# A change to a kernel

A Trainium2 kernel in Tile. Each change is traced through the code before it is run; then its result is given, and at the end why.

## The inputs

From the reference program:

~~~python
D_MODEL = 1024
BATCH = 1
SEQ = 256
DEPTH = 2
CONV_CH = D_MODEL // 2
CONV_WIDTH = 31
SB_HEADS = 8
SB_HEAD_DIM = 64
SB_WIDTH = SB_HEADS * SB_HEAD_DIM
Q_BLOCK = 128
EV_IN = 2 * CONV_CH + 3 * SB_WIDTH
EV_OUT_IN = CONV_CH + SB_WIDTH
LRU_WIDTH = D_MODEL
LRU_BLOCKS = 8
LRU_BLOCK_SIZE = LRU_WIDTH // LRU_BLOCKS
LRU_CONV_WIDTH = 4
LRU_C = 8.0
N_GROUPS = 4
EXPERTS_PER_GROUP = 4
N_EXPERTS = N_GROUPS * EXPERTS_PER_GROUP
TOP_K = 2
GROUP_SCORE_K = 2
D_FF_EXPERT = 512
MOE_BLOCK = 128
N_EVEN = (DEPTH + 1) // 2
N_ODD = DEPTH // 2
EPS = 1e-6
GRID_W = 64
CTX_LEN = 256
HEAD_DIM = 64
BLOCK = 128
WINDOW = 128
A_HEADS = 4
A_KV_HEADS = 2
B_HEADS = 4
B_KV_HEADS = 2
C_HEADS = 8
C_Q_RANK = 256
C_KV_RANK = 128
C_NOPE_DIM = 64
C_ROPE_DIM = 32
C_V_DIM = 64
D_MIX = (A_HEADS + B_HEADS) * HEAD_DIM + C_HEADS * C_V_DIM
D_FF = 4 * D_MODEL
ROPE_THETA = 10000.0
NORM_EPS = 1e-6
NEG_INF = -1e30
DEEPNORM_ALPHA = (2 * DEPTH) ** 0.25
DEEPNORM_BETA = (8 * DEPTH) ** -0.25
def setup_inputs(seed=0):
    out = dict(first_inputs(seed))
    for name, value in second_inputs(seed + 1).items():
        if name != "x":
            out[name + "_2"] = value
    return out
def setup_inputs(seed=0):
    import zlib
    import numpy as np
    out = dict(_drawn_inputs(seed))
    spreads = {}
    factors = {'ev_dw_b': 3.266,
     'ev_ln_g': 3.429,
     'ev_ln_b': 5.492,
     'ev_q_g': 2.865,
     'ev_k_g': 4.342,
     'od_conv_b': 2.675,
     'od_rg_b': 8.0,
     'od_ig_b': 4.665,
     'ctx_2': 6.501,
     'c_ctx_2': 2.748,
     'b_mod_2': 7.107,
     'sink_a_2': 64.0,
     'q_norm_b_2': 8.0,
     'k_norm_b_2': 8.0,
     'mla_q_norm_2': 8.0,
     'mla_kv_norm_2': 8.0,
     'w_uq_2': 5.377,
     'w_uk_2': 5.838}
    for name, (base, spread) in spreads.items():
        noise = np.random.default_rng([zlib.crc32(name.encode()), seed]).standard_normal(out[name].shape)
        drawn = base * np.exp(spread * noise) if base else spread * noise
        out[name] = __import__('jax').numpy.asarray(drawn.astype(out[name].dtype))
    for name, factor in factors.items():
        out[name] = (out[name] * factor).astype(out[name].dtype)
    return out
~~~

## The kernel

This version passes the check below. Parts that the changes do not touch are left out, as marked.

~~~python
import math
from contextlib import ExitStack, contextmanager
import numpy as np
import concourse.bacc as bacc
import concourse.bass as bass
import concourse.tile as tile
from concourse import mybir
from concourse.bass_utils import run_bass_kernel_spmd
F32 = mybir.dt.float32
F32R = mybir.dt.float32r
BF16 = mybir.dt.bfloat16
I32 = mybir.dt.int32
AF = mybir.ActivationFunctionType
OP = mybir.AluOpType
AX = mybir.AxisListType
PSUM = bass.MemoryType.PSUM
# ... lines 17 to 23 stand in the diff
BIG = 1e30
def _t8(v):
    v = np.asarray(v)
    return np.ascontiguousarray(v.reshape(-1, 128).T)
def _strips(w):
    w = np.asarray(w)
    k, n = w.shape
    return w.reshape(k // 128, 128, n // 128, 128).transpose(2, 1, 0, 3)
def _consts():
    c = {}
    i = np.arange(128)
    c["ident"] = np.eye(128)
# ... lines 36 to 51 left out
    def tab(rd):
# ... lines 53 to 57 left out
        a = np.concatenate([row[:, None] * inv, col[:, None] * inv], axis=-1).astype(np.float32)
# ... lines 59 to 75 left out
    c["iota"] = np.tile(i[None, :], (128, 1)).astype(np.float32)
    c["lower"] = np.tile((i[None, :4] < i[:4, None]).reshape(1, 16), (128, 8))
    b1 = ("tri_incl", "tri_strict", "sb_mask", "selr", "iota", "lower")
    b2 = ("wm01", "wm10", "rot64", "rot32", "cos64", "sin64", "cos32", "sin32")
# ... lines 80 to 83 left out
def _params(a):
# ... lines 85 to 87 left out
    def rows(v):
        return np.tile(np.asarray(v).reshape(1, -1), (128, 1))
# ... lines 90 to 126 left out
def prep(a):
    a = {k: np.asarray(v) for k, v in a.items()}
    r = {}
    r["xT"] = a["x"][0].T.reshape(8, 128, S).transpose(1, 0, 2)
    r["cT"] = a["ctx_2"][0].T.reshape(8, 128, S).transpose(1, 0, 2)
    for i, g in enumerate(_consts()):
        r[f"cst{i}"] = np.concatenate([v for _, v in g], 1)
    r["pv"] = np.concatenate([v for _, v in _params(a)], 1)
    r["mod_w"] = a["mod_w"]
    r["w_mod2"] = a["w_mod_2"]
    ev = a["ev_in_w"][0]
    r["ev_in"] = _strips(ev[:, :2048])
    r["ev_v"] = ev[:, 2048:].reshape(4, 2, 128, 512).transpose(0, 2, 1, 3)
    r["ev_out"] = _strips(a["ev_out_w"][0]).reshape(8, 128, 2, 4, 128).transpose(2, 0, 1, 3, 4)
    r["od_in"] = _strips(a["od_in_w"][0])
    r["od_gate"] = np.stack([a["od_rg_w"][0], a["od_ig_w"][0]]).transpose(2, 0, 1, 3)
    r["od_out"] = _strips(a["od_out_w"][0])
    r["w1"], r["w3"], r["w2"] = a["ex_w1"], a["ex_w3"], a["ex_w2"]
    hp = [0, 2, 1, 3]
    def heads(w, n, order):
        return np.concatenate([w[..., h * n:(h + 1) * n] for h in order], -1)
    wi, vi, kr, uq, wo = [], [], [], [], []
    for l in range(2):
        w = a["w_in_2"][l]
        o = np.cumsum([0, 256, 128, 128, 256, 128, 128, 256, 128, 32])
        aq, ak, av, bq, bk, bv, cq, ckv, ckr = [w[:, o[i]:o[i + 1]] for i in range(9)]
        wi.append(_strips(np.concatenate([heads(aq, 64, hp), ak, heads(bq, 64, hp), bk, cq, ckv], 1)))
        vi.append(np.concatenate([av, bv], 1).reshape(2, 4, 128, 256).transpose(0, 2, 1, 3))
        kr.append(np.tile(ckr.reshape(8, 128, 1, 32), (1, 1, 4, 1)).transpose(1, 0, 2, 3).reshape(128, 1024))
        u = a["w_uq_2"][l].reshape(256, 8, 96)
        un = u[:, :, :64].reshape(256, 512)
        ur = u[:, :, 64:].reshape(256, 256)
        uq.append(_strips(np.concatenate([un, ur], 1)))
        q = a["w_out_2"][l]
        q = np.concatenate([q[64 * h:64 * h + 64] for h in (0, 2, 1, 3, 4, 6, 5, 7)] + [q[512:]], 0)
        wo.append(_strips(q))
    r["wi2"], r["vi2"], r["kr2"] = np.stack(wi), np.stack(vi), np.stack(kr)
    r["uq2"], r["wo2"] = np.stack(uq).transpose(0, 2, 1, 3, 4), np.stack(wo)
    r["ukv2"] = np.concatenate([a["w_uk_2"], a["w_uv_2"]], 2)
    r["fc1"] = np.stack([_strips(a["w_fc1_2"][l]) for l in range(2)])
    r["fc2"] = np.stack([np.stack([_strips(a["w_fc2_2"][l][1024 * q:1024 * q + 1024]) for q in range(4)])
                         for l in range(2)])
    return {k: np.ascontiguousarray(v) for k, v in r.items()}
def body(tc, A, out, co, po):
    nc = tc.nc
    V, G, T, SC, SY = nc.vector, nc.gpsimd, nc.tensor, nc.scalar, nc.sync
    RW = "tile"
    RAW, HL = 6, 3
    with ExitStack() as ctx:
        keep = ctx.enter_context(tc.tile_pool(name="keep", bufs=1))
        wp = ctx.enter_context(tc.tile_pool(name="wp", bufs=1))
        sm = ctx.enter_context(tc.tile_pool(name="sm", bufs=1))
        pools = []
        @contextmanager
        def phase(name, psum=True):
            with ExitStack() as st:
                a = st.enter_context(tc.tile_pool(name=name, bufs=1, reuse_waits=RW))
                b = st.enter_context(tc.tile_pool(name=name + "_p", bufs=1, space=PSUM, reuse_waits=RW)) if psum else pools[-1][1]
# ... lines 185 to 187 left out
        def ps(tag="L"):
            return pools[-1][1].tile([128, 512], F32, tag=tag, bufs=banks[tag], name="ps" + tag)
        banks = {}
        def U(dt=F32, name="u", bufs=1, pool=None):
            return (pool or pools[-1][0]).tile([128, 512], dt, tag=name, bufs=bufs, name=name)
        def K1(name, bufs=2, pool=None):
            return (pool or pools[-1][0]).tile([128, S], F32, tag=name, bufs=bufs, name=name)
        class Act:
            def __init__(self, n, w=S, dt=F32, name="a", bufs=None, pool=None):
                self.w, self.per = w, 512 // w
                m = -(-n // self.per)
                self.t = [U(dt, name, bufs or m, pool) for _ in range(m)]
            def __call__(self, k, a=0, b=None):
                o = (k % self.per) * self.w
                return self.t[k // self.per][:, o + a:o + (self.w if b is None else b)]
        po, npo = po
        pv = keep.tile([128, npo], F32, name="pv")
        xT = keep.tile([128, 8, S], F32, name="xT")
        cT = keep.tile([128, 8, S], F32, name="cT")
        SY.dma_start(out=pv, in_=A["pv"])
        ctile = {}
        def consts(i):
            if i:
                t = keep.tile([128, max(co[1][1], co[2][1])], F32, tag="cst", bufs=1, name="cst")
            else:
                t = keep.tile([128, co[0][1]], F32, name="cst0")
            SY.dma_start(out=t[:, :co[i][1]], in_=A[f"cst{i}"])
            for n, (o, w) in co[i][0].items():
                ctile[n] = (t, o, w)
        def C(n, a=None, b=None):
            t, o, w = ctile[n]
            return t[:, o + (a or 0):o + (w if b is None else b)]
        def Pv(n, a=None, b=None):
            o, w = po[n]
            return pv[:, o + (a or 0):o + (w if b is None else b)]
        ones = keep.tile([128, 128], F32, name="ones")
        V.memset(ones, 1.0)
        epst = keep.tile([128, 2], F32, name="epst")
# ... lines 226 to 230 left out
        nosync = mybir.DependencyInfo(mybir.DependencyClass.NoSync, mybir.DependencyReason.DATA)
        table = {"set": None, "load": None, "users": []}
        def tables(want):
            if table["set"] != want:
                before = table["users"] or [table["load"]] * bool(table["load"])
                ld = SC.preload_act_table_set(want).ins
                for u in before:
                    tc.add_manual_dep(ld, u, nosync, reason="table order")
                table.update(set=want, load=ld.name, users=[])
        def func(o, i, f, **kw):
            tables(sets[f])
            r = SC.activation(o, i, f, **kw).ins
            if table["load"]:
                tc.add_manual_dep(r, table["load"], nosync, reason="table order")
            table["users"].append(r.name)
        def new_block():
# ... lines 247 to 254 stand in the diff
                t = wp.tile([128, 1024], F32, tag="raw", bufs=RAW, name="raw")
            dst = t[:, :w] if sh is None else t[:, :w].rearrange("p (a b) -> p a b", a=sh)
            SY.dma_start(out=dst, in_=src)
            return t
        def sub(eng, o, a, hi):
            eng.tensor_sub(o, a, hi)
        def split_w(raw, pool=0, w=1024):
            turn[2] += 1
            q, b = (more[0], XH) if more and turn[2] % (HL + XH) >= HL else (wp, HL)
            hi = q.tile([128, 1024], F32R, tag="wh", bufs=b, name="wh")
            lo = q.tile([128, 1024], F32R, tag="wl", bufs=b, name="wl")
            SC.copy(hi[:, :w], raw[:, :w])
            turn[0] += pool
            g = turn[0] >= 10
            turn[0] %= 10
            sub(G if g else V, lo[:, :w], raw[:, :w], hi[:, :w].bitcast(F32))
            return hi, lo
        def split(hi, lo, src, eng=None):
            SC.copy(hi, src)
            sub(eng or V, lo, src, hi.bitcast(F32))
        def mm3(o, wh, wl, xh, xl, start, stop):
            T.matmul(o, lhsT=wh, rhs=xh, start=start, stop=False)
            T.matmul(o, lhsT=wl, rhs=xh, start=False, stop=False)
            T.matmul(o, lhsT=wh, rhs=xl, start=False, stop=stop)
        def linear(src, xh, xl, o, pool=0, nk=8, segs=None):
            wh, wl = split_w(load(src, nk, nk * 128), pool, nk * 128)
            for g in segs or [None]:
                og, ag = (o, ()) if g is None else (o[:, g[0]:g[1]], g)
                for k in range(nk):
                    c = slice(k * 128, k * 128 + 128)
                    mm3(og, wh[:, c], wl[:, c], xh(k, *ag), xl(k, *ag), k == 0, k == nk - 1)
        def cond_cols(parts, name):
            t = keep.tile([128, len(parts), 8], F32, name=name)
            for i, c in enumerate(parts):
                func(t[:, i, :], Pv(c), AF.Silu)
            w = 32 // len(parts)
            z = keep.tile([128, 8, 32], F32, name=name + "r")
# ... lines 292 to 294 left out
        def mod_steps(wsrc, l, g, cols, dst, bias, after=None):
# ... lines 296 to 341 left out
        def fill(n, anyway=False):
            if "M" not in banks and "ab" not in banks and not anyway:
                return
            for _ in range(min(n, len(queue))):
                queue.pop(0)[1]()
        def later(name, steps):
            queue.extend((name, f) for f in steps)
        def need(*names):
            last = max([i + 1 for i, q in enumerate(queue) if q[0] in names], default=0)
            fill(last)
# ... lines 352 to 354 left out
        def colsum(src, nk, w=S):
            if nk < 4:
                o = ps("X")
                for k in range(nk):
                    T.matmul(o[:, :w], lhsT=ones, rhs=src(k), start=k == 0, stop=k == nk - 1)
                return o[:, :w]
            p = ps("X")
            for k in range(nk):
                c = 32 * (k % 4)
                T.matmul(p[c:c + 32, :w], lhsT=ones[:, 0:32], rhs=src(k), start=k < 4, stop=k >= nk - 4)
            e = U(name="cs", bufs=2)
            SC.copy(e[:, :w], p[:, :w])
            o = ps("X")
            T.matmul(o[:, :w], lhsT=C("sum4"), rhs=e[:, :w], start=True, stop=True)
            return o[:, :w]
        def rstd_of(dst, o, n, ep=0):
            w = dst.shape[1]
            ev = EPS / ALPHA ** 2 if ep else EPS
            func(dst, o, AF.Ln, scale=1.0 / n, bias=epst[:, ep:ep + 1])
            func(dst, dst, AF.Exp, scale=-0.5)
            t = U(name="nr", bufs=2)[:, :w]
            SC.activation(t, dst, AF.Square)
# ... lines 377 to 384 stand in the diff
                else:
                    V.tensor_mul(sq(k), x[:, k, :], x[:, k, :])
            o = colsum(sq, 8)
            rs = K1("rs")
            rstd_of(rs, o, D)
            return rs
        modT = [keep.tile([128, 6, 1, 8], F32, name=f"modT{l}") for l in range(2)]
        gain = [keep.tile([128, 2, 8], F32, name=f"gain{l}") for l in range(2)]
        def mod1(l, g):
            def after():
                if g in (1, 4):
                    n = "mix_g" if g == 1 else "ffn_g"
                    V.scalar_tensor_tensor(gain[l][:, g // 3, :], modT[l][:, g, 0, :], 1.0, Pv(f"{n}{l}"),
                                           op0=OP.add, op1=OP.mult)
            return mod_steps(A["mod_w"], l, g, cond1, modT[l][:, g], Pv(f"mod_b{l}"), after)
        def m1(l, g):
            return modT[l][:, g, 0, :]
        def norm_split(x, l, hh, hl):
            rs = rms_of(x)
            sh = m1(l, 0)
            for k in range(8):
                t = K1("nt", 3)
                V.scalar_tensor_tensor(t, x[:, k, :], gain[l][:, 0, k:k + 1], rs, op0=OP.mult, op1=OP.mult)
                SC.activation(hh(k), t, AF.Identity, bias=sh[:, k:k + 1])
                V.scalar_tensor_tensor(hl(k), t, sh[:, k:k + 1], hh(k).bitcast(F32), op0=OP.add, op1=OP.subtract)
        def even_mixer():
            hh, hl = Act(8, S, F32R, "hh"), Act(8, S, F32R, "hl")
            norm_split(xT, 0, hh, hl)
            w = Pv("dw_w").rearrange("p (a b) -> p a b", a=4)
            NP = 1
            u, cv = Act(4, name="u"), Act(4, name="cv")
            def conv(s, eng):
                SC.activation(cv(s), u(s), AF.Identity, scale=w[:, s, 30:31], bias=Pv("dw_b")[:, s:s + 1])
                for t in range(1, 31):
                    if eng is G:
                        p = K1("cp")
                        G.tensor_mul(p[:, t:], u(s, 0, S - t), w[:, s, 30 - t:31 - t].to_broadcast([128, S - t]))
# ... lines 422 to 438 left out
            for j in range(4):
                wh, wl = split_w(load(A["ev_v"][j], 2))
                for i in range(2):
                    kc = 2 * j + i
# ... lines 443 to 453 left out
            def heads(j):
                for d, base, gn in ((q, 8, "q_g"), (k, 12, "k_g")):
                    o = ps()
                    linear(A["ev_in"][base + j], hh, hl, o[:, :S])
                    sq = K1("sqh")
                    SC.activation(sq, o[:, :S], AF.Square)
                    SC.copy(d(j), o[:, :S])
                    o2 = ps("X")
                    T.matmul(o2[:, :S], lhsT=C("blk64"), rhs=sq, start=True, stop=True)
                    rs = K1("rs")
# ... lines 464 to 466 left out
            def attention(j):
                oo = ps("O")
                wts = []
                for i in range(2):
# ... lines 471 to 474 left out
                    zz, ab = U(name="zz", bufs=4)[:, :384], U(name="ab", bufs=3)[:, :384]
# ... lines 476 to 508 left out
            for s in range(NP, 4):
# ... lines 510 to 513 left out
            sq = Act(4, name="sq4")
            for s in range(4):
                V.scalar_tensor_tensor(cv(s), o, -1.0 / 512, cv(s), op0=OP.mult, op1=OP.add)
                SC.activation(sq(s), cv(s), AF.Square)
            o = colsum(sq, 4)
            rs = K1("rs")
            rstd_of(rs, o, 512)
            for s in range(4):
                V.tensor_mul(cv(s), cv(s), rs)
            for s in range(4):
                func(cv(s), cv(s), AF.Silu, scale=Pv("ln_g")[:, s:s + 1], bias=Pv("ln_b")[:, s:s + 1])
            for s in range(4):
                split(ch(s), cl(s), cv(s))
            fill(4)
            out_half(0, ch, cl)
        def out_half(h, ch, cl):
            for n in range(8):
                o = ps()
                linear(A["ev_out"][h, n], lambda k: ch(4 * h + k), lambda k: cl(4 * h + k), o[:, :S], nk=4)
                V.scalar_tensor_tensor(xT[:, n, :], o[:, :S], m1(0, 2)[:, n:n + 1], xT[:, n, :], op0=OP.mult, op1=OP.add)
        def out_proj(src, ch, cl, l):
            need(("a", l, 2))
            for n in range(8):
                o = ps()
                linear(src[n], ch, cl, o[:, :S])
                V.scalar_tensor_tensor(xT[:, n, :], o[:, :S], m1(l, 2)[:, n:n + 1], xT[:, n, :], op0=OP.mult, op1=OP.add)
# ... lines 540 to 547 stand in the diff
            V.tensor_copy(rw32[:, :, 0:16], Pv("rw").rearrange("p (a b) -> p a b", a=8))
        def b2(n, dt=F32):
            return pools[-1][0].tile([128, 2, n], dt, tag=f"rt{n}_{dt}", bufs=8, name="rt")
        def router(xg, rs, sh):
            o = ps("X")
            for k in range(8):
                c = 32 * (k % 4)
                T.matmul(o[c:c + 32, :S], lhsT=rw32[:, k, :], rhs=xg(k), start=k < 4, stop=k >= 4)
            for k in range(8):
                c = 32 * (k % 4)
# ... lines 558 to 564 stand in the diff
                T.matmul(o2[:, 16 * m:16 * m + 16], lhsT=b, rhs=C("selr"), start=True, stop=False)
                T.matmul(o2[:, 16 * m:16 * m + 16], lhsT=e[:, m * 128:(m + 1) * 128], rhs=C("selr"), start=False, stop=True)
            sc = b2(16)
            func(sc, o2[:, 0:32].rearrange("p (m e) -> p m e", m=2), AF.Exp, scale=-1.0)
            V.tensor_scalar(sc, sc, 1.0, None, op0=OP.add)
            V.reciprocal(sc, sc)
            bi = b2(16)
            V.tensor_tensor(bi, sc, Pv("rb").unsqueeze(1).to_broadcast([128, 2, 16]), OP.add)
            f = lambda t: t.rearrange("p m g -> p (m g)")
            two = lambda t: t.rearrange("p m (g a) -> p (m g) a", a=2)
            def rank(v, n):
                t = pools[-1][0].tile([128, n, 2, 4], F32, tag=f"rk{n}", bufs=2, name="rk")
                g = n // 4
                me = v.rearrange("p (g a) -> p g a", a=4).unsqueeze(3).to_broadcast([128, g, 4, 4])
                ot = v.rearrange("p (g a) -> p g a", a=4).unsqueeze(2).to_broadcast([128, g, 4, 4])
                w = lambda i: t[:, :, i, :].rearrange("p (g a) b -> p g a b", a=4)
                V.tensor_tensor(w(1), ot, me, OP.is_equal)
                V.tensor_tensor(w(0), ot, me, OP.is_gt)
                V.tensor_tensor(w(1), w(1), C("lower", 0, 4 * n).rearrange("p (g a b) -> p g a b", a=4, b=4), OP.mult)
                r = pools[-1][0].tile([128, n], F32, tag=f"rr{n}", bufs=2, name="rr")
                V.tensor_reduce(r, t.rearrange("p n i b -> p n (i b)"), axis=AX.X, op=OP.add)
                return r
            h = rank(f(bi), 32)
            mk = b2(16)
            V.tensor_scalar(f(mk), h, 2.0, None, op0=OP.is_lt)
            tp = b2(16)
            V.tensor_tensor(tp, bi, mk, OP.mult)
            gs = b2(4)
            V.tensor_reduce(f(gs), f(tp).rearrange("p (g a) -> p g a", a=4), axis=AX.X, op=OP.add)
            sg = rank(f(gs), 8)
# ... lines 595 to 644 stand in the diff
                            first = True
# ... lines 646 to 667 stand in the diff
                    oy = [ps("Y"), ps("Y")]
                    for k in range(4):
                        for h in range(2):
# ... lines 671 to 693 stand in the diff
            th = [[U(F32R, "th", 4) for _ in range(2)] for _ in range(2)]
            tl = [[U(F32R, "tl", 4) for _ in range(2)] for _ in range(2)]
            for m in range(2):
                for h in range(2):
                    o = ps("Y")
# ... lines 699 to 813 stand in the diff
        def lam_setup():
            lam = Pv("lam")
            e, t, z2, cl = [sm.tile([128, 8], F32, tag="lam", bufs=4, name="lam") for _ in range(4)]
            SC.activation(e, lam, AF.Abs)
            func(e, e, AF.Exp, scale=-1.0)
            V.tensor_scalar(t, e, 2.0, None, op0=OP.add)
            V.reciprocal(t, t)
            V.tensor_mul(e, e, t)
            V.tensor_mul(z2, e, e)
            V.memset(t, 1.0 / 15)
            for q in (13, 11, 9, 7, 5, 3, 1):
# ... lines 825 to 830 left out
        def odd_mixer():
            assert not any(q[0] in (("a", 1, 0), ("a", 1, 1)) for q in queue)
            hh, hl = Act(8, S, F32R, "hh"), Act(8, S, F32R, "hl")
            norm_split(xT, 1, hh, hl)
            xc, r, ix, u = Act(8, name="xc"), Act(8, name="r"), Act(8, name="ix"), Act(8, name="uu")
            y = Act(8, name="sq")
            w = Pv("cv_w").rearrange("p (a b) -> p a b", a=8)
            gw = [[U(name="gw", bufs=4) for _ in range(2)] for _ in range(2)]
            for q in range(2):
                for h in range(2):
                    SY.dma_start(out=gw[q][h].rearrange("p (a b) -> p a b", a=4), in_=A["od_gate"][:, q, 4 * h:4 * h + 4])
            for s in range(8):
                o = ps()
                linear(A["od_in"][8 + s], hh, hl, o[:, :S])
# ... lines 845 to 887 left out
        def modulate(l, g, hh, hl, s, bp, ks=range(8)):
            a, b = s * S, s * S + S
            for k in ks:
                t = K1("hm", 2, bp)
                sc, sh = mod2T[l][:, g + 1, s, k:k + 1], mod2T[l][:, g, s, k:k + 1]
# ... lines 893 to 901 left out
        def whole_norm(l, nm, s, then=None):
            x = src2[s]
            o = colsum(lambda k: x[:, k, :], 8)
            sq = Act(8, name="sq")
# ... lines 906 to 909 left out
            rs = K1("rs")
# ... lines 911 to 918 left out
        def layer_norm(l, nm, s, then=None):
# ... lines 920 to 930 left out
                o = ps("X")
# ... lines 932 to 935 left out
            def after(k):
# ... lines 937 to 942 left out
                sq = st["sq"]
# ... lines 944 to 956 left out
                if k == 7:
                    o2, e = total(st["p"])
                    o3 = ps("X")
# ... lines 960 to 986 left out
            o = ps("X")
# ... lines 988 to 992 left out
        def head_norm(d, o, gname, n):
            sq = U(name="nr", bufs=2)
            SC.activation(sq[:, :n], o[:, :n], AF.Square)
            o2 = ps("X")
            T.matmul(o2[:, :n], lhsT=C("blk64"), rhs=sq[:, :n], start=True, stop=True)
            rs = U(name="rsn", bufs=2)
# ... lines 999 to 1010 left out
                        o = ps("S")
# ... lines 1012 to 1033 left out
                        o2 = ps("T")
# ... lines 1035 to 1045 left out
        def mixer2(l, bp, hs):
# ... lines 1047 to 1055 left out
            first = [(), (2, 0), (2, 0, 1)][0]
# ... lines 1057 to 1100 left out
                def f(i, q0, k0, o):
                    r = slice(64 * i, 64 * i + 64)
                    mm3(o, q[j][0][r, q0:q0 + 128], q[j][1][r, q0:q0 + 128], kk[0][r, k0:512], kk[1][r, k0:512], True, True)
                return f
            def low_q():
                cq, sq = [], []
# ... lines 1107 to 1114 left out
                rs = U(name="rsn", bufs=2)
# ... lines 1116 to 1122 left out
            def low_k():
                o = lin(8, 512)
                t, sq = [U(name="tm", bufs=3) for _ in range(2)]
# ... lines 1126 to 1128 left out
                rs = U(name="rsn", bufs=2)
# ... lines 1130 to 1149 left out
            if l == 0:
# ... lines 1151 to 1161 left out
                kc = rotary_k()
            else:
# ... lines 1164 to 1171 left out
                kc = rotary_k()
# ... lines 1173 to 1189 left out
            for jr in range(2):
# ... lines 1191 to 1195 left out
                for j in (2 * jr, 2 * jr + 1):
                    kk = kc[2 * (j % 2):2 * (j % 2) + 2]
# ... lines 1198 to 1210 left out
                    def f(i, q0, k0, o, kk=kk, qc=qc):
                        T.matmul(o, lhsT=qc[i][0:96, q0:q0 + 128], rhs=kk[i][0:96, k0:512], start=True, stop=True)
# ... lines 1213 to 1242 left out
        def mlp2(l, hh, hl, bp):
# ... lines 1244 to 1246 left out
            for q in range(4):
# ... lines 1248 to 1253 left out
                gs = [(U(F32R, "gh", 16), U(F32R, "gl", 8) if n < 4 else U(F32R, "o", 8, bp)) for n in range(8)]
# ... lines 1255 to 1291 left out
        with tc.tile_pool(name="wx", bufs=1) as wx:
            more.append(wx)
            with phase("ev"):
                banks.clear(); banks.update(L=3, X=1, Z=2, O=1, M=1)
                first = mod1(0, 0) + mod1(0, 1)
# ... lines 1297 to 1326 left out
        with ExitStack() as st:
            bp = st.enter_context(tc.tile_pool(name="b2", bufs=1, reuse_waits=RW))
# ... lines 1329 to 1349 left out
~~~

## The check

Each version is built for the chip and then run in the instruction-level simulator with its race detector on. The run must end, and the outputs must be finite and agree with the reference within bounds. A version can fail by a data race, a semaphore race, a deadlock, NaN or inf, wrong values, a read of memory that it has not written, or a refusal by the build. The simulator fills memory that was never written with NaN and refuses most reads of bytes that still belong to an earlier tile. Tile gives a tile its slot at its first write; tiles of one tag take their slots in the order in which the code first writes them, while other ready work may be reordered; a deadlock over slots is found when the kernel is built.

## Change 1, to the kernel above

~~~diff
--- before.py
+++ after.py
@@ -17,7 +17,9 @@
 S = 256
 D = 1024
 NE = 16
-CAP = 128
+PASSES = [[0], [1], [2, 3], [4, 5], [6, 7], [8, 9, 10, 11], [12, 13, 14, 15]]
+GROUPS = [[0, 1], [2, 3], [4, 5, 6]]
+CAPS = [128 // len(p) for p in PASSES for _ in p]
 ALPHA = 4.0 ** 0.25
 EPS = 1e-6
 NEG = -1e30
@@ -247,8 +249,15 @@
             t = sm.tile([128, 1], F32, tag="pin", bufs=2, name="pin")
             table.update(load=SC.copy(t, xT[:, 0, 0:1]).ins.name, users=[])
         turn, more, XR, XH = [0, -1, -1], [], 5, 1
+        deep = [None]
         def load(src, sh=None, w=1024):
             turn[1] += 1
+            if deep[0]:
+                pool, tag, n = deep[0][turn[1] % len(deep[0])]
+                t = pool.tile([128, 1024], F32 if tag == "raw" else F32R, tag=tag, bufs=n, name=tag)
+                t = t if tag == "raw" else t.bitcast(F32)
+                d = SY.dma_start(out=t[:, :w] if sh is None else t[:, :w].rearrange("p (a b) -> p a b", a=sh), in_=src)
+                return t, d.ins.name
             if more and turn[1] % (RAW + XR) >= RAW:
                 t = more[0].tile([128, 1024], F32, tag="raw", bufs=XR, name="raw")
             else:
@@ -377,8 +386,8 @@
             V.scalar_tensor_tensor(t, o, n * ev, t, op0=OP.add, op1=OP.mult)
             V.tensor_scalar(t, t, -0.5 / n, 1.5, op0=OP.mult, op1=OP.add)
             V.tensor_mul(dst, dst, t)
-        def rms_of(x, name="sq", bufs=None):
-            sq = Act(8, name=name, bufs=bufs)
+        def rms_of(x, sq=None):
+            sq = sq or Act(8, name="sq")
             for k in range(8):
                 if k % 2:
                     SC.activation(sq(k), x[:, k, :], AF.Square)
@@ -540,8 +549,13 @@
         tris = keep.tile([128, 128], BF16, name="tris")
         oneb = keep.tile([128, 128], BF16, name="oneb")
         rw32 = keep.tile([128, 8, 32], F32, name="rw32")
-        XB = 7
+        rooms = keep.tile([128, 5, 4], F32, name="rooms")
+        landed = mybir.DependencyInfo(mybir.DependencyClass.Sync, mybir.DependencyReason.DATA)
         def moe_setup():
+            V.memset(rooms, 0.0)
+            for n in (1, 2, 4):
+                for i in range(n):
+                    V.memset(rooms[128 // n * i:128 // n * (i + 1), n, i:i + 1], 1.0)
             V.memset(oneb, 1.0)
             V.tensor_copy(tris, C("tri_strict"))
             V.memset(rw32, 0.0)
@@ -558,7 +572,7 @@
                 T.matmul(o[c:c + 32, S:S + 1], lhsT=rw32[:, k, :], rhs=sh[:, k:k + 1], start=k < 4, stop=k >= 4)
             b = pools[-1][0].tile([128, 128], F32, tag="shb", bufs=1, name="shb")
             SC.copy(b, o[:, S:S + 1].to_broadcast([128, 128]))
-            e = K1("lg")
+            e = K1("lg", 1)
             V.tensor_mul(e, o[:, :S], rs)
             o2 = ps("X")
             for m in range(2):
@@ -595,50 +609,82 @@
             V.tensor_scalar(sg, sg, 0.0, None, op0=OP.is_equal)
             V.tensor_tensor(f(mk).rearrange("p (g a) -> p g a", a=4), f(mk).rearrange("p (g a) -> p g a", a=4),
                             sg.unsqueeze(2).to_broadcast([128, 8, 4]), OP.mult)
-            mp, mb = b2(8), b2(8, BF16)
-            V.tensor_tensor(f(mp), two(mk)[:, :, 0], two(mk)[:, :, 1], OP.max)
-            V.tensor_copy(mb, mp)
+            mb = b2(16, BF16)
+            V.tensor_copy(mb, mk)
             o3 = ps("X")
-            T.matmul(o3[:, 0:8], lhsT=tris, rhs=mb[:, 0, :], start=True, stop=True)
-            T.matmul(o3[:, 8:16], lhsT=tris, rhs=mb[:, 1, :], start=True, stop=False)
-            T.matmul(o3[:, 8:16], lhsT=oneb, rhs=mb[:, 0, :], start=False, stop=True)
-            T.matmul(o3[:, 16:24], lhsT=oneb, rhs=mb[:, 0, :], start=True, stop=False)
-            T.matmul(o3[:, 16:24], lhsT=oneb, rhs=mb[:, 1, :], start=False, stop=True)
-            slot, off = b2(8), b2(8)
-            V.tensor_scalar(off, mp, -1.0, 1000.0, op0=OP.add, op1=OP.mult)
-            V.tensor_tensor(slot, o3[:, 0:16].rearrange("p (m e) -> p m e", m=2), mp, OP.mult)
+            T.matmul(o3[:, 32:48], lhsT=oneb, rhs=mb[:, 0, :], start=True, stop=False)
+            T.matmul(o3[:, 32:48], lhsT=oneb, rhs=mb[:, 1, :], start=False, stop=True)
+            T.matmul(o3[:, 0:16], lhsT=tris, rhs=mb[:, 0, :], start=True, stop=True)
+            T.matmul(o3[:, 16:32], lhsT=tris, rhs=mb[:, 1, :], start=True, stop=False)
+            T.matmul(o3[:, 16:32], lhsT=oneb, rhs=mb[:, 0, :], start=False, stop=True)
+            i16 = C("iota", 0, 16)
+            a16 = lambda t: t.unsqueeze(2).to_broadcast([128, 16, 16])
+            o16 = lambda t: t.unsqueeze(1).to_broadcast([128, 16, 16])
+            big = lambda: pools[-1][0].tile([128, 2, 16, 16], F32, tag="pm", bufs=2, name="pm")
+            one = lambda n: sm.tile([128, 16], F32, tag=n, bufs=2, name=n)
+            key, rk, ids = one("key"), one("rkc"), one("ids")
+            V.scalar_tensor_tensor(key, o3[:, 32:48], 16.0, i16, op0=OP.mult, op1=OP.subtract)
+            t = big()
+            V.tensor_tensor(t[:, 0], o16(key), a16(key), OP.is_gt)
+            V.tensor_reduce(rk, t[:, 0], axis=AX.X, op=OP.add)
+            pm = big()
+            V.tensor_tensor(pm[:, 0], o16(rk), a16(i16), OP.is_equal)
+            V.tensor_tensor(pm[:, 1], pm[:, 0], o16(i16), OP.mult)
+            V.tensor_reduce(ids, pm[:, 1], axis=AX.X, op=OP.add)
+            idi = sm.tile([128, 16], I32, tag="idi", bufs=2, name="idi")
+            V.tensor_copy(idi, ids)
+            slot, off = b2(16), b2(16)
+            V.tensor_scalar(off, mk, -1.0, 1000.0, op0=OP.add, op1=OP.mult)
+            V.tensor_tensor(slot, o3[:, 0:32].rearrange("p (m e) -> p m e", m=2), mk, OP.mult)
             V.tensor_tensor(slot, slot, off, OP.add)
-            mxc = sm.tile([128, 1], F32, tag="mxc", bufs=2, name="mxc")
-            V.tensor_reduce(mxc, o3[:, 16:24], axis=AX.X, op=OP.max)
+            def ranked(v):
+                r, t = b2(16), big()
+                for m in range(2):
+                    V.tensor_tensor(t[:, m], pm[:, 0], o16(v[:, m, :]), OP.mult)
+                V.tensor_reduce(r.rearrange("p m r -> p (m r)"), t.rearrange("p m r e -> p (m r) e"), axis=AX.X, op=OP.add)
+                return r
+            sr = ranked(slot)
             gt = b2(16)
             V.tensor_tensor(gt, sc, mk, OP.mult)
             den = b2(1)
             V.tensor_reduce(den, gt, axis=AX.X, op=OP.add)
             V.reciprocal(den, den)
             V.tensor_tensor(gt, gt, den.to_broadcast([128, 2, 16]), OP.mult)
-            return gt, slot, mxc
-        def overflow(l, th, tl, gt, slot, mxc):
+            gr = ranked(gt)
+            cap, mxc = one("cap"), sm.tile([128, 1], F32, tag="mxc", bufs=2, name="mxc")
+            V.memset(cap, float(CAPS[-1]))
+            for r in range(1, NE):
+                if CAPS[r] < CAPS[r - 1]:
+                    V.tensor_scalar(key, rk, float(r), float(CAPS[r - 1] - CAPS[r]), op0=OP.is_lt, op1=OP.mult)
+                    V.tensor_add(cap, cap, key)
+            V.tensor_sub(key, o3[:, 32:48], cap)
+            V.tensor_reduce(mxc, key, axis=AX.X, op=OP.max)
+            V.tensor_scalar(mxc, mxc, 0.0, None, op0=OP.max)
+            return gt, slot, gr, sr, idi, cap, mxc
+        def wide3(n):
+            sh = {"P": [128, 2, 384], "PT": [128, 3, S], "xg": [128, 8, 384]}[n]
+            return pools[-1][0].tile(sh, F32 if n == "xg" else F32R, tag=n, bufs=2, name=n)
+        def overflow(l, th, tl, gt, slot, cap, mxc):
             mi = sm.tile([128, 1], I32, tag="mxi", bufs=2, name="mxi")
             V.tensor_copy(mi, mxc)
             ET = mybir.EngineType
             n = nc.values_load(mi[0:1, 0:1], engines=[ET.PE, ET.Activation, ET.DVE, ET.Pool], min_val=0, max_val=S)
-            buf = lambda: U(F32R, "xl", XB).bitcast(F32)
-            with tc.If(n > CAP):
-                sl2 = b2(8)
-                V.tensor_scalar(sl2, slot, -float(CAP), None, op0=OP.add)
+            buf = lambda: U(F32R, "yh", 4).bitcast(F32)
+            with tc.If(n > 0):
+                sl2 = b2(16)
+                V.tensor_tensor(sl2, slot, cap.unsqueeze(1).to_broadcast([128, 2, 16]), OP.subtract)
                 for e in range(NE):
-                    P, PT = U(F32R, "P", 2), U(F32R, "PT", 2)
+                    P, PT, xg = wide3("P"), wide3("PT"), wide3("xg")
                     for m in range(2):
-                        V.tensor_scalar(P[:, m * 128:m * 128 + 128], C("iota"), sl2[:, m, e // 2:e // 2 + 1], None, op0=OP.is_equal)
+                        V.tensor_scalar(P[:, m, :128], C("iota"), sl2[:, m, e:e + 1], None, op0=OP.is_equal)
                     o, o2 = ps("X"), ps("T")
                     for m in range(2):
-                        pm = P[:, m * 128:m * 128 + 128]
+                        pm = P[:, m, :128]
                         T.transpose(o[:, m * 128:m * 128 + 128], pm.bitcast(F32), C("ident"))
                         T.matmul(o2[:, 0:1], lhsT=pm.bitcast(F32), rhs=gt[:, m, e:e + 1], start=m == 0, stop=m == 1)
-                    SC.copy(PT[:, :S].bitcast(F32), o[:, :S])
+                    SC.copy(PT[:, 0, :].bitcast(F32), o[:, :S])
                     gs = sm.tile([128, 1], F32, tag="ogs", bufs=2, name="ogs")
                     V.tensor_copy(gs, o2[:, 0:1])
-                    xg = Act(8, 128, F32, "xh", XB)
                     for h in range(2):
                         o = ps("X")
                         for k in range(4):
@@ -646,22 +692,22 @@
                             for src in (th, tl):
                                 for m in range(2):
                                     T.matmul(o[:, k * 128:k * 128 + 128], lhsT=src[m][h][:, k * 128:k * 128 + 128],
-                                             rhs=P[:, m * 128:m * 128 + 128], start=first, stop=src is tl and m == 1)
+                                             rhs=P[:, m, :128], start=first, stop=src is tl and m == 1)
                                     first = False
-                        SC.copy(xg.t[h], o)
+                        SC.copy(xg[:, 4 * h:4 * h + 4, :128], o.rearrange("p (a b) -> p a b", a=4))
                     oa, ob = ps("ab"), ps("ab")
                     for w, o in ((A["w1"], oa), (A["w3"], ob)):
                         for j in range(8):
                             r = buf()
                             G.dma_start(out=r, in_=w[l, e, j * 128:(j + 1) * 128, :])
-                            T.matmul(o, lhsT=xg(j), rhs=r, start=j == 0, stop=j == 7)
-                    ea, sa = U(name="ah", bufs=2), U(name="sa", bufs=2)
+                            T.matmul(o, lhsT=xg[:, j, :128], rhs=r, start=j == 0, stop=j == 7)
+                    ea, sa = U(F32R, "yl", 4).bitcast(F32), U(name="sa", bufs=2)
                     SC.activation(ea, oa, AF.Exp, scale=-1.0)
                     V.tensor_scalar(ea, ea, 1.0, None, op0=OP.add)
                     V.reciprocal(ea, ea)
                     V.tensor_mul(sa, ea, oa)
                     V.tensor_mul(sa, sa, ob)
-                    o, at = ps("T"), U(name="al", bufs=2)
+                    o, at = ps("T"), U(name="at", bufs=2)
                     for k in range(4):
                         T.transpose(o[:, 128 * k:128 * k + 128], sa[:, 128 * k:128 * k + 128], C("ident"))
                     SC.copy(at, o)
@@ -671,23 +717,24 @@
                             r = buf()
                             G.dma_start(out=r, in_=A["w2"][l, e, k * 128:(k + 1) * 128, h * 512:(h + 1) * 512])
                             T.matmul(oy[h], lhsT=at[:, k * 128:k * 128 + 128], rhs=r, start=k == 0, stop=k == 3)
-                    y = [U(name="yh", bufs=4) for _ in range(2)]
+                    y = [U(F32R, "yl", 4).bitcast(F32) for _ in range(2)]
                     for h in range(2):
                         SC.activation(y[h], oy[h], AF.Copy, scale=gs[:, 0:1])
                     for k in range(8):
                         o = ps("X")
-                        T.matmul(o[:, :S], lhsT=y[k // 4][:, (k % 4) * 128:(k % 4) * 128 + 128], rhs=PT[:, :S].bitcast(F32),
+                        T.matmul(o[:, :S], lhsT=y[k // 4][:, (k % 4) * 128:(k % 4) * 128 + 128], rhs=PT[:, 0, :].bitcast(F32),
                                  start=True, stop=True)
                         V.scalar_tensor_tensor(xT[:, k, :], o[:, :S], m1(l, 5)[:, k:k + 1], xT[:, k, :],
                                                op0=OP.mult, op1=OP.add)
         def moe(l):
             need(("a", l, 3), ("a", l, 4))
             tables(sets[AF.Exp])
-            hf = Act(8, S, F32, "xl", XB)
+            hft, sqt = wide3("xg"), wide3("xg")
+            hf = lambda k, a=0, b=S: hft[:, k, a:b]
             for k in range(8):
                 SC.activation(hf(k), xT[:, k, :], AF.Copy, scale=gain[l][:, 1, k:k + 1])
-            rs = rms_of(xT, "xh", XB)
-            gt, slot, mxc = router(hf, rs, m1(l, 3))
+            rs = rms_of(xT, lambda k: sqt[:, k, :S])
+            gt, slot, gr, sr, idi, cap, mxc = router(hf, rs, m1(l, 3))
             for k in range(8):
                 (G if k < 2 else V).tensor_mul(hf(k), hf(k), rs)
                 SC.activation(hf(k), hf(k), AF.Identity, bias=m1(l, 3)[:, k:k + 1])
@@ -699,115 +746,114 @@
                     for k in range(4):
                         T.transpose(o[:, 128 * k:128 * k + 128], hf(4 * h + k, m * 128, m * 128 + 128), C("ident"))
                     split(th[m][h], tl[m][h], o)
-            gh, gl = b2(16), b2(16)
-            ghl = sm.tile([128, 2, 16, 2], F32R, tag="ghl", bufs=2, name="ghl")
-            SC.copy(ghl[:, :, :, 0], gt)
-            V.tensor_sub(ghl[:, :, :, 1], gt, ghl[:, :, :, 0].bitcast(F32))
             fill(20 if l == 0 else 20)
             need(("a", l, 5), *[("b", 0, g) for g in range(2 * l)])
             settle()
+            ids = [nc.values_load(idi[0:1, r:r + 1], engines=[mybir.EngineType.SP], min_val=0, max_val=NE - 1)
+                   for r in range(NE)]
+            wide = lambda p: 128 // len(PASSES[p])
             def prep(g):
-                P, PT = U(F32R, "P", 2), U(F32R, "PT", 2)
-                P = P.rearrange("p (m i s) -> p m i s", m=2, i=2)
-                for m in range(2):
-                    for i in range(2):
-                        V.tensor_scalar(P[:, m, i, :], C("iota"), slot[:, m, 2 * g + i:2 * g + i + 1], None, op0=OP.is_equal)
-                xh, xl = Act(8, S, F32R, "xh", XB), Act(8, S, F32R, "xl", XB)
-                bk = ["X", "Y", "X", "Y", "ab", "X", "Y", "X"] if g == 0 and 0 else ["X"] * 8
-                for k in range(0, 8, 2):
-                    for src, dst in ((th, xh), (tl, xl)):
-                        o = ps(bk.pop())
-                        for kk in range(2):
-                            for m in range(2):
-                                c = (k + kk) % 4 * 128
-                                T.matmul(o[:, 256 * kk:256 * kk + 256], lhsT=src[m][k // 4][:, c:c + 128],
-                                         rhs=P[:, m].rearrange("p a b -> p (a b)"), start=m == 0, stop=m == 1)
-                        (V.tensor_copy if g == 0 and src is tl and 1 else SC.copy)(dst.t[k // 2], o)
-                o = ps("X")
-                for i in range(2):
+                ps_ = GROUPS[g]
+                n = 128 * len(ps_)
+                P, PT, xg = wide3("P"), wide3("PT"), wide3("xg")
+                for i, p in enumerate(ps_):
+                    w = wide(p)
+                    for q, r in enumerate(PASSES[p]):
+                        for m in range(2):
+                            V.tensor_scalar(P[:, m, 128 * i + w * q:128 * i + w * q + w], C("iota", 0, w),
+                                            sr[:, m, r:r + 1], None, op0=OP.is_equal)
+                step = 512 // n
+                for k in range(0, 8, step):
+                    o = ps("X")
+                    for kk in range(step):
+                        c = (k + kk) % 4 * 128
+                        for j, (src, m) in enumerate([(th, 0), (th, 1), (tl, 0), (tl, 1)]):
+                            T.matmul(o[:, n * kk:n * kk + n], lhsT=src[m][(k + kk) // 4][:, c:c + 128], rhs=P[:, m, :n],
+                                     start=j == 0, stop=j == 3)
+                    src = o[:, :n * step].rearrange("p (a b) -> p a b", a=step)
+                    (SC.copy if k // step % 2 else V.tensor_copy)(xg[:, k:k + step, :n], src)
+                gs = []
+                for i, p in enumerate(ps_):
+                    o = ps("X")
                     for m in range(2):
-                        T.transpose(o[:, i * S + m * 128:i * S + m * 128 + 128], P[:, m, i, :].bitcast(F32), C("ident"))
-                SC.copy(PT, o)
-                o = ps("X")
-                for i in range(2):
-                    e = 4 * g + 2 * i
+                        T.transpose(o[:, m * 128:m * 128 + 128], P[:, m, 128 * i:128 * i + 128].bitcast(F32), C("ident"))
+                    a, b = PASSES[p][0], PASSES[p][-1] + 1
                     for m in range(2):
-                        T.matmul(o[:, 4 * i:4 * i + 4], lhsT=P[:, m, i, :], rhs=ghl[:, m, e:e + 2, :].rearrange("p e c -> p (e c)"),
+                        T.matmul(o[:, S:S + b - a], lhsT=P[:, m, 128 * i:128 * i + 128].bitcast(F32), rhs=gr[:, m, a:b],
                                  start=m == 0, stop=m == 1)
-                gs = sm.tile([128, 4], F32, tag="gs", bufs=4, name="gs")
-                V.tensor_reduce(gs, o[:, 0:8].rearrange("p (i c) -> p i c", c=2), axis=AX.X, op=OP.add)
-                return xh, xl, PT, gs
-            def up_(e, pr):
-                xh, xl, _, gs = pr
-                c = (e % 4 // 2 * 128, e % 4 // 2 * 128 + 128)
+                    SC.copy(PT[:, i, :], o[:, :S])
+                    t = sm.tile([128, 4], F32, tag="gsq", bufs=2, name="gsq")
+                    g1 = sm.tile([128, 1], F32, tag="gs", bufs=6, name="gs")
+                    V.tensor_tensor(t[:, :b - a], o[:, S:S + b - a], rooms[:, b - a, :b - a], OP.mult)
+                    V.tensor_reduce(g1, t[:, :b - a], axis=AX.X, op=OP.add)
+                    gs.append(g1)
+                return {p: (xg[:, :, 128 * i:128 * i + 128], PT[:, i, :], gs[i]) for i, p in enumerate(ps_)}
+            def tiles(p, loads, units):
+                w = wide(p)
+                for n, (o, x, c, first, last) in enumerate(units):
+                    for i in range(len(loads)):
+                        r = T.matmul(o[w * i:w * i + w, :], lhsT=x[:, w * i:w * i + w], rhs=loads[i][0][:, c:c + 512],
+                                     start=first, stop=last)
+                        if n == 0 and i == 0:
+                            for _, d in loads[1:]:
+                                tc.add_manual_dep(r.ins, d, landed, reason="side by side")
+            def up_(p, pr):
+                xg, _, gs = pr
                 oa, ob = ps("ab"), ps("ab")
                 for w, o in ((A["w1"], oa), (A["w3"], ob)):
                     for j in range(4):
-                        wh, wl = split_w(load(w[l, e, j * 256:(j + 1) * 256, :].rearrange("(a p) n -> p a n", p=128), 2), 0)
-                        for q in range(2):
-                            kc = 2 * j + q
-                            a, b = wh[:, q * 512:(q + 1) * 512], wl[:, q * 512:(q + 1) * 512]
-                            T.matmul(o, lhsT=xh(kc, *c), rhs=a, start=kc == 0, stop=False)
-                            T.matmul(o, lhsT=xl(kc, *c), rhs=a, start=False, stop=False)
-                            T.matmul(o, lhsT=xh(kc, *c), rhs=b, start=False, stop=kc == 7)
+                        ls = [load(w[l][bass.ds(ids[r], 1), j * 256:(j + 1) * 256, :].rearrange("o (a p) n -> p (o a) n", p=128), 2)
+                              for r in PASSES[p]]
+                        tiles(p, ls, [(o, xg[:, 2 * j + q, :], q * 512, j + q == 0, j + q == 4) for q in range(2)])
                 sa = U(name="sa", bufs=2)
                 func(sa, oa, AF.Silu)
-                V.scalar_tensor_tensor(sa, sa, gs[:, e % 4:e % 4 + 1], ob, op0=OP.mult, op1=OP.mult)
+                V.scalar_tensor_tensor(sa, sa, gs, ob, op0=OP.mult, op1=OP.mult)
                 o = ps("T")
                 for k in range(4):
                     T.transpose(o[:, 128 * k:128 * k + 128], sa[:, 128 * k:128 * k + 128], C("ident"))
-                ah, al = U(F32R, "ah", 2), U(F32R, "al", 2)
-                split(ah, al, o)
-                return ah, al
-            def down(e, aa, oy):
-                ah, al = aa
-                if oy is None:
-                    oy = [ps("Y"), ps("Y")]
+                at = U(name="at", bufs=2)
+                V.tensor_copy(at, o)
+                return at
+            def down(p, at):
+                oy = [ps("Y"), ps("Y")]
                 for k in range(4):
-                    wh, wl = split_w(load(A["w2"][l, e, k * 128:(k + 1) * 128, :]))
-                    kk = slice(128 * k, 128 * k + 128)
-                    for n in range(2):
-                        a, b = wh[:, n * 512:(n + 1) * 512], wl[:, n * 512:(n + 1) * 512]
-                        T.matmul(oy[n], lhsT=ah[:, kk], rhs=a, start=e % 2 + k == 0, stop=False)
-                        T.matmul(oy[n], lhsT=al[:, kk], rhs=a, start=False, stop=False)
-                        T.matmul(oy[n], lhsT=ah[:, kk], rhs=b, start=False, stop=e % 2 == 1 and k == 3)
-                return oy
-            def rows(oy):
+                    ls = [load(A["w2"][l][bass.ds(ids[r], 1), k * 128:(k + 1) * 128, :].rearrange("o p n -> p (o n)"))
+                          for r in PASSES[p]]
+                    tiles(p, ls, [(oy[n], at[:, 128 * k:128 * k + 128], n * 512, k == 0, k == 3) for n in range(2)])
                 y = []
                 for n in range(2):
                     yh, yl = U(F32R, "yh", 4), U(F32R, "yl", 4)
                     split(yh, yl, oy[n])
                     y.append((yh, yl))
                 return y
-            def combine(pr, ys):
-                PT = pr[2]
+            def combine(todo):
                 for k in range(0, 8, 2):
                     o = ps("X")
                     for kk in range(2):
                         c = (k + kk) % 4 * 128
-                        for i in ys:
-                            for h in range(2):
-                                T.matmul(o[:, 256 * kk:256 * kk + 256], lhsT=ys[i][k // 4][h][:, c:c + 128],
-                                         rhs=PT[:, i * S:i * S + S], start=i == min(ys) and h == 0, stop=i == max(ys) and h == 1)
+                        t = [(y[k // 4][h][:, c:c + 128], PT) for PT, y in todo for h in range(2)]
+                        for i, (a, b) in enumerate(t):
+                            T.matmul(o[:, 256 * kk:256 * kk + 256], lhsT=a, rhs=b, start=i == 0, stop=i == len(t) - 1)
                     for kk in range(2):
                         V.scalar_tensor_tensor(xT[:, k + kk, :], o[:, 256 * kk:256 * kk + 256], m1(l, 5)[:, k + kk:k + kk + 1],
                                                xT[:, k + kk, :], op0=OP.mult, op1=OP.add)
-            pr, aa, ys, oy = {0: prep(0)}, {}, {}, None
-            for e in range(NE + 1):
-                if e < NE:
-                    aa[e] = up_(e, pr[e // 4])
-                if e % 4 == 1 and e // 4 + 1 < NE // 4:
-                    pr[e // 4 + 1] = prep(e // 4 + 1)
-                if e:
-                    oy = down(e - 1, aa.pop(e - 1), oy)
-                    if e % 2 == 0:
-                        ys[e // 2 % 2 ^ 1] = rows(oy)
-                        oy = None
-                    if e % 4 == 0 or e == NE - 2:
-                        combine(pr[(e - 1) // 4], ys)
-                        ys = {}
+            deep[0] = [(wp, "raw", RAW)] * RAW + [(more[0], "raw", XR)] * XR + \
+                [(q, t, n) for q, n in ((wp, HL), (more[0], XH)) for t in ("wh", "wl") for _ in range(n)]
+            pr, at, todo, groups = prep(0), {}, [], list(range(1, len(GROUPS)))
+            NP = len(PASSES)
+            for p in range(NP + 1):
+                if p < NP:
+                    at[p] = up_(p, pr[p])
+                if p:
+                    todo.append((pr[p - 1][1], down(p - 1, at.pop(p - 1))))
+                    if len(todo) == 2 or p == NP:
+                        combine(todo)
+                        todo = []
+                if groups and GROUPS[groups[0]][0] == p + 2:
+                    pr.update(prep(groups.pop(0)))
+            deep[0] = None
             tables(sets[AF.Exp])
-            overflow(l, th, tl, gt, slot, mxc)
+            overflow(l, th, tl, gt, slot, cap, mxc)
             new_block()
         clam = keep.tile([128, 8], F32, name="clam")
         nclam = keep.tile([128, 8], F32, name="nclam")
~~~

### Trace

1. Hunks in order.
 - Constants: `CAP` becomes `PASSES`, `GROUPS`, `CAPS`.
 - `load`: a `deep` branch over tags raw/wh/wl in pools wp and wx, returning a pair.
 - `rms_of`: takes an `sq` accessor.
 - `moe_setup`: a new keep tile `rooms`; `XB` goes.
 - `router`: `lg` drops to 1 buffer; per-expert slots, `key`, `rk`, `pm`, `ids`, `idi`, `cap`, `sr`, `gr`; new tag pm with 2 slots.
 - `overflow`: wide P/PT/xg, `n > 0`, buffers from yh/yl.
 - `moe`: hf and sq move into xg tiles; prep by group; `tiles` by column strips; weights fetched at run-time expert ids; `combine` over two passes.

2. `CAPS`: PASSES lengths are 1,1,2,2,2,4,4, giving 128 twice, 64 six times and 32 eight times, 16 entries. The `cap` loop fires at r=2 (64 added where rk<2) and r=8 (32 added where rk<8), onto 32. The results are 128, 64 and 32, matching CAPS by rank.

3. Rank: `key` is 16*count-e, so all keys differ. `t[:, 0]` at (a,b) tests key[b]>key[a], and the sum over b is the rank of a. `pm[:, 0]` at (r,e) tests rk[e]==r, a permutation; times e and summed it gives ids[r]. The counts come from `oneb`, so every partition agrees, and row 0 of `idi` is valid. `V.scalar_tensor_tensor(key, o3[:, 32:48], 16.0, i16` has one PSUM tensor, which is legal.

4. Do the three groups in `o3` disturb each other? Each start clears the bank's bits, but columns 32:48 finish before 0:16 begins, and 0:16 before 16:32. The Trainium skill's PSUM page says start clears bits and not data, and each group is complete by then. Harmless.

5. Tag pm has 2 slots and four tiles per router: t, pm, then one for each `ranked` call. Could the fourth demand pm's slot while its own writer reads pm? Strict rotation would do that. Slots are taken from a free pool at first write: the third tile takes t's slot after `rk` is reduced, and the fourth takes the third's after `sr` is reduced. With pm live there is always one slot to come free. No cycle.

6. Tag rt16 has 8 slots: sc, bi, mk, tp, slot, off, sr, gt, then gr as the ninth. tp, off and bi are dead by then, as is sc after `gt`. Later `sl2` finds room too.

7. Slots and gates. `slot` is the prefix sum times mk, or -1000 for an unchosen token. `sr` picks one expert per rank exactly. In prep pass 2 (ranks 2,3; w=64), room q fills P columns 128i+64q to +64 against iota 0..63; slots at or above 64 match nothing and are left to overflow. Gates: P transposed times `gr[:, m, a:b]` gives b-a columns, and `rooms[:, b - a, :b - a]` keeps column q on room q. `rooms` is memset to zero, then partitions 0, 32, 64 or 96 onward get ones; index 4 is within 5.

8. Overflow reach: `slot - cap` is matched against 0..127. 256 tokens times 2 choices is 512, so rank 2 holds at most 170 (under 192), rank 8 at most 56 (under 160), and ranks 0 and 1 at most 256 (128+128). All tokens are covered. Unchosen ones stay negative.

9. prep shapes: groups give n=256, 256, 384; step is 2, 2, 1, at most 512 columns. Each region's four matmuls end before the next region's start clears bits. Written xg columns are :n, and passes read only 128i..128i+128 below n, so no unwritten column is read. Overflow likewise writes and reads :128.

10. `tiles`, first unit of pass 5 (w=32): outputs at partitions 0, 32, 64, 96, each with start. The zero region is bank by quadrant, so the four do not clear one another. Width 64 takes two quadrants each. Last unit: `j + q == 4` holds only at j=3, q=1; `j + q == 0` only at the first. In down, k==0 and k==3 apply for both n, in separate oy banks. All strips use K=128, so these are column tiles, which that page allows in one bank on disjoint partitions. Both operands are F32, the wh/wl tiles through a bitcast on both write and read.

11. `deep` list: 6+5+3+3+1+1=19 entries, the bufs agreeing with `RAW`, `XR`, `HL`, `XH`. A pass of four takes four distinct slots. The first matmul waits by `landed` for loads 1..3; those loads need only older matmuls, so no cycle arises. Does anything call `load` through `split_w` while deep is set? prep, up_, down and combine do not, and `deep[0] = None` precedes overflow.

12. Buffer lifetimes. prep(1) follows up_(0) and prep(2) follows up_(2), since 4==2+2. Two xg slots: hft and sqt die before prep(0) and prep(1) need theirs; group 0's xg is finished after up_(1). PT of group 0 is last read in combine at p=2, which stands before prep(2). Combines come at p=2, 4, 6 and 7 with passes (0,1), (2,3), (4,5), (6). yh and yl hold 2 per pass, 4 live. gs: seven allocations over 6 slots, and the first two die by up_(1). `at`: two live, two slots.

13. Down: `at` holds features by slots for each k, so `x[:, w*i:w*i+w]` selects room i, and loads[i] is that rank's w2. combine multiplies y (slot by feature) with PT (slot by token). Only finished `oy` tiles are split, and each rank's expert agrees with `ids[r]`.

14. Space: added P+PT 12288, xg 24576, at 4096, pm 4096, together 45056 bytes. Removed xh+xl 28672, P+PT 8192, ah+al 8192, together 45056. `lg` returns 1024 and the rt8 tags 768, rt16 in BF16 costs 512, and the small tiles cost about 350. No growth in the moe phases.

15. Addresses: `w[l][bass.ds(ids[r], 1), ...]` on SP, with ids bounded 0..15. Merging `(o a)` with o of size 1 changes no bytes. Sixteen SP registers per layer are held; whether the builder accepts this is not printed and cannot be settled here. The SP loads wait on `idi`, which comes from V and has no dependence on those DMAs.

16. In the `hf` move, `rms_of(xT, lambda k: sqt[:, k, :S])` passes a truthy callable and every sq(k) is written before colsum. Transposes read `hf(4 * h + k, a, b)` within S.

17. Weighing: no printed line breaks ordering, indexing or space. The riskiest new access is the run-time weight fetch into mixed slots; the tag buffers match exactly. Leftover risk is register supply and the size-1 merge in the build. The forecast is a pass.

Verdict before the run: it passes the check (chance of passing: 76 in 100).

### Result

The version passed the check.

## Why change 1 passed

A near version deadlocked:

~~~text
DeadlockException: Deadlock detected!
Tile cst_12360 (needed by I-12361, InstDMACopy from kernel.py::216) is waiting for a slot of tag 'cst' (without tag= or offset=, a tile's tag is its name) of pool 'keep' (bufs=1); all of that tag's slots are held by cst_139.
Tile PT_2920 (needed by I-2995, InstTensorCopy from kernel.py::784) is waiting for a slot of tag 'PT' (without tag= or offset=, a tile's tag is its name) of pool 'moe0' (bufs=2); all of that tag's slots are held by PT_2591, PT_2703.
Tile psX_3010 (needed by I-3011, InstMatmult from kernel.py::779) is waiting for a slot of tag 'X' of pool 'moe0_p' (bufs=2); all of that tag's slots are held by psX_2990, psX_3000.
[cut]
~~~

From that version to this one:

~~~diff
--- before.py
+++ after.py
@@ -845,6 +845,4 @@
                 if p < NP:
                     at[p] = up_(p, pr[p])
-                    if groups and p + 1 == GROUPS[groups[0]][0] - 1 or groups and p + 1 == GROUPS[groups[0]][0]:
-                        pr.update(prep(groups.pop(0)))
                 if p:
                     todo.append((pr[p - 1][1], down(p - 1, at.pop(p - 1))))
@@ -852,4 +850,6 @@
                         combine(todo)
                         todo = []
+                if groups and GROUPS[groups[0]][0] == p + 2:
+                    pr.update(prep(groups.pop(0)))
             deep[0] = None
             tables(sets[AF.Exp])
~~~

The tightest place is tag "PT": `wide3` gives it `bufs=2`, and three groups each take one tile. Group 0's PT is last read by the first `combine(todo)`, at p=2, so group 2's `prep` must stand behind that call. The line `if groups and GROUPS[groups[0]][0] == p + 2:`, placed after the combine block, does this: prep(1) runs at the end of p=0, and prep(2) at the end of p=2.

In the near version the removed test fired for group 2 at p=2 as well (p + 1 is 4 - 1), but right after `up_`, before `down(1)` and the combine. Its message fits: PT_2920 waits while PT_2591 and PT_2703, likely groups 0 and 1, hold both slots. psX_2990 and psX_3000, likely prep(2)'s own, hold both slots of "X", and psX_3010 waits for one. The combine that would free group 0's PT takes its `ps("X")` tiles later in the code, so it stays behind them.

The rule is stated with the check: tiles of one tag are first written in code order. The message shows the held slots. The cst line is likely only work further behind. The deadlock was found while building, so nothing reached a chip.

The trace in hindsight. The forecast was right. Step 12 decided it: "PT of group 0 is last read in combine at p=2, which stands before prep(2)" is exactly the order that the near version broke. The trace ranked the weight fetch of step 11 as riskier, yet it had closed the real place with the right line.

Recounted: 19 `deep` entries, combines at p=2, 4, 6 and 7, seven gs tiles over 6 slots, and 45056 bytes both added and removed.

Steps 15 and 17 left open whether the builder accepts sixteen SP registers and the `(o a)` merge; the pass settles both. It also confirms that the pm and rt16 slots of steps 5 and 6 cause no build deadlock.

To carry over. When a prefetching stage is moved inside a software-pipelined loop, count the slots of each tile that it allocates, and check that the last reader of the oldest holder stands earlier in the code, including any shared PSUM tag which that reader itself needs.
